# A change to a kernel

A Trainium2 kernel in Tile for eight cores. Each change is traced through the code before it is run; then its result is given, and at the end why.

## The inputs

From the reference program:

~~~python
D_MODEL = 1024
BATCH = 1
SEQ = 256
DEPTH = 2
D_MIX = D_MODEL
D_POOL = D_MIX // 2
D_HGRN = D_MIX - D_POOL
POOL_WINDOWS = (2, 4, 8, 16)
N_POOL_GROUPS = len(POOL_WINDOWS)
POOL_GROUP_DIM = D_POOL // N_POOL_GROUPS
HGRN_HEADS = 4
HGRN_HEAD_DIM = D_HGRN // HGRN_HEADS
CHUNK = 64
D_IN = D_POOL + 4 * D_HGRN
D_FF = ((8 * D_MODEL // 3 + 127) // 128) * 128
ALPHA = (2.0 * DEPTH) ** 0.25
BETA = (8.0 * DEPTH) ** -0.25
LN_EPS = 1e-5
RMS_EPS = 1e-6
kernel_name = "macaron_pool_hgrn2_deepnorm_hybrid"
_drawn_inputs = setup_float32
def setup_float32(seed: int = 0) -> dict:
    key = jax.random.key(0)
    ks = jax.random.split(key, 16)
    nrm = jax.random.normal
    f32 = jnp.float32
    x = nrm(ks[0], (BATCH, SEQ, D_MODEL), f32)
    w_in = nrm(ks[1], (DEPTH, D_MODEL, D_IN), f32) * D_MODEL ** -0.5
    pool_w = nrm(ks[2], (DEPTH, N_POOL_GROUPS, POOL_GROUP_DIM, POOL_GROUP_DIM), f32) * POOL_GROUP_DIM ** -0.5
    pool_scale = 1.0 + 0.02 * nrm(ks[3], (DEPTH, D_POOL), f32)
    lb_param = 0.5 * nrm(ks[4], (DEPTH, D_HGRN), f32)
    hgrn_norm_g = 1.0 + 0.02 * nrm(ks[5], (DEPTH, HGRN_HEAD_DIM), f32)
    w_out = nrm(ks[6], (DEPTH, D_MIX, D_MODEL), f32) * (D_MIX ** -0.5 * BETA)
    ffn1_gate = nrm(ks[7], (DEPTH, D_MODEL, D_FF), f32) * D_MODEL ** -0.5
    ffn1_up = nrm(ks[8], (DEPTH, D_MODEL, D_FF), f32) * D_MODEL ** -0.5
    ffn1_down = nrm(ks[9], (DEPTH, D_FF, D_MODEL), f32) * (D_FF ** -0.5 * BETA)
    ffn2_gate = nrm(ks[10], (DEPTH, D_MODEL, D_FF), f32) * D_MODEL ** -0.5
    ffn2_up = nrm(ks[11], (DEPTH, D_MODEL, D_FF), f32) * D_MODEL ** -0.5
    ffn2_down = nrm(ks[12], (DEPTH, D_FF, D_MODEL), f32) * (D_FF ** -0.5 * BETA)
    ln_g = 1.0 + 0.02 * nrm(ks[13], (DEPTH, 3, D_MODEL), f32)
    ln_b = 0.02 * nrm(ks[14], (DEPTH, 3, D_MODEL), f32)
    return {"x": x, "w_in": w_in, "pool_w": pool_w, "pool_scale": pool_scale, "lb_param": lb_param,
            "hgrn_norm_g": hgrn_norm_g, "w_out": w_out, "ffn1_gate": ffn1_gate, "ffn1_up": ffn1_up,
            "ffn1_down": ffn1_down, "ffn2_gate": ffn2_gate, "ffn2_up": ffn2_up, "ffn2_down": ffn2_down,
            "ln_g": ln_g, "ln_b": ln_b}
def setup_float32(seed=0):
    import zlib
    import numpy as np
    out = dict(_drawn_inputs(seed))
    spreads = {}
    factors = {'pool_scale': 8.0, 'hgrn_norm_g': 8.0}
    for name, (base, spread) in spreads.items():
        noise = np.random.default_rng([zlib.crc32(name.encode()), seed]).standard_normal(out[name].shape)
        drawn = base * np.exp(spread * noise) if base else spread * noise
        out[name] = __import__('jax').numpy.asarray(drawn.astype(out[name].dtype))
    for name, factor in factors.items():
        out[name] = (out[name] * factor).astype(out[name].dtype)
    return out
def setup_inputs():
    return {k: jnp.asarray(v).astype(jnp.bfloat16) for k, v in setup_float32(0).items()}
~~~

## The kernel

This version passes the check below. Parts that the changes do not touch are left out, as marked.

~~~python
import ml_dtypes
import numpy as np
from concourse import mybir
import concourse.bass as bass
AF = mybir.ActivationFunctionType
ALU = mybir.AluOpType
BF = mybir.dt.bfloat16
F32 = mybir.dt.float32
I32 = mybir.dt.int32
ET = mybir.EngineType
GROUPS = [list(range(8))]
ALPHA = 4.0 ** 0.25
ALPHA_HI = float(np.float32(ALPHA).astype(ml_dtypes.bfloat16))
ALPHA_LO = ALPHA - ALPHA_HI
LN_EPS = 1e-5
RMS_EPS = 1e-6
FCH = [(0, 128), (128, 128), (256, 96)]
NLEV = 6
DEFER = ((0, 1), (0, 2), (1, 0), (1, 1))
AG_LOADS = {(0, 0, 0): 2.2, (0, 0, 1): 3.2, (0, 1, 0): 3.2, (1, 0, 1): 2.2, (1, 1, 0): 3.2}
def input_shard_spec():
    ax = ("core_a", "core_b", "hbm")
    col = (None, None, ax)
    row = (None, ax, None)
    return {
        "ffn1_gate": col, "ffn1_up": col, "ffn1_down": row,
        "ffn2_gate": col, "ffn2_up": col, "ffn2_down": row,
    }
# ... lines 29 to 42 left out
def _stat_table():
    b = np.kron(np.eye(16), np.ones((8, 8))) / 1024
    eps = np.zeros((128, 2))
    eps[:, 1] = LN_EPS
    return np.concatenate([b, eps], 1).astype(np.float32)
def _pool_table():
    out = np.zeros((4, 128, 3, 128), np.float32)
    for g, w in enumerate((2, 4, 8, 16)):
        m = np.zeros((256, 256), np.float32)
        for t in range(256):
            lo = max(0, t - w + 1)
            m[lo:t + 1, t] = 1.0 / min(t + 1, w)
            m[t, t] -= 1.0
        out[g, :, 0] = m[:128, :128]
        out[g, :, 1] = m[128:, 128:]
        out[g, :, 2] = m[:128, 128:]
    return out.reshape(4 * 128, 3 * 128).astype(ml_dtypes.bfloat16)
def kernel(tc, ins, outs):
    nc = tc.nc
    V, A, P, T = nc.vector, nc.scalar, nc.gpsimd, nc.tensor
# ... lines 63 to 70 left out
    with st:
        sb = st.enter_context(tc.sbuf_pool(name="sb", bufs=1))
        wk = st.enter_context(tc.sbuf_pool(name="wk", bufs=1))
        ps = st.enter_context(tc.psum_pool(name="ps", bufs=2))
        ps1 = st.enter_context(tc.psum_pool(name="ps1", bufs=1))
        NC = 128 * 7 + NLEV * 32
        cst = sb.tile([128, NC], BF, name="cst")
# ... lines 78 to 83 left out
        stt = sb.tile([128, 130], F32, name="stt")
        sumb, epsc = stt[:, 0:128], stt[:, 128:130]
        zero = sb.tile([128, 512], BF, name="zero")
        V.memset(zero[:], 0.0)
        pm = sb.tile([128, 3, 128], BF, name="pm")
        vec = sb.tile([128, 128], BF, name="vec")
        xin = sb.tile([128, 2, 1024], BF, name="xin")
        xv = ins["x"][0].rearrange("(h t) d -> t h d", h=2)
        dummy = sb.tile([128, 8], BF, name="dummy")
# ... lines 93 to 96 left out
        W, loads = {}, []
        def ld(cost, out, in_, name=""):
            loads.append((cost, out, in_, name))
        def load_ffn(l, f):
            wg = sb.tile([128, 8, 352], BF, name=f"wg{l}{f}")
            wu = sb.tile([128, 8, 352], BF, name=f"wu{l}{f}")
            wd = sb.tile([128, 3, 1024], BF, name=f"wd{l}{f}")
            g = ins[f"ffn{f}_gate"][l].rearrange("(k p) f -> p k f", p=128)
            u = ins[f"ffn{f}_up"][l].rearrange("(k p) f -> p k f", p=128)
            def down():
                d = ins[f"ffn{f}_down"][l]
                for k in range(2):
                    ld(0.8, wd[:, k, :], d[128 * k:128 * k + 128, :], f"wd{l}{f}")
                ld(0.6, wd[0:96, 2, :], d[256:352, :], f"wd{l}{f}")
# ... lines 111 to 121 left out
        def load_mix(l):
            w = ins["w_in"][l].rearrange("(k p) f -> p k f", p=128)
            wf = sb.tile([128, 8, 128], BF, name=f"wf{l}")
            wq = sb.tile([128, 8, 128], BF, name=f"wq{l}")
            wsg = sb.tile([128, 8, 64], BF, name=f"wsg{l}")
            wvu = sb.tile([128, 8, 256], BF, name=f"wvu{l}")
            wo = sb.tile([128, 1024], BF, name=f"wo{l}")
            pw = sb.tile([128, 64], BF, name=f"pw{l}")
# ... lines 130 to 142 left out
        def after(i, dep):
            tc.add_manual_dep(i.ins, dep.ins.name, mybir.DependencyInfo(
                mybir.DependencyClass.Sync, mybir.DependencyReason.DATA), reason="pace")
        def issue(us, dep=None):
            while loads and us > 0:
                cost, out, in_, _ = loads.pop(0)
                i = nc.sync.dma_start(out=out, in_=in_)
                if dep is not None:
                    after(i, dep)
                us -= cost
        load_ffn(0, 1)
        issue(100)
        def late_consts():
            nc.scalar.dma_start(out=cst[:, 128:NC], in_=ctab[:, 128:NC])
            nc.scalar.dma_start(out=stt[:], in_=stab[:, :])
            nc.scalar.dma_start(out=vec[0:48, :], in_=ins["ln_g"].rearrange("l i (q f) -> (l i q) f", q=8))
            nc.scalar.dma_start(out=vec[48:96, :], in_=ins["ln_b"].rearrange("l i (q f) -> (l i q) f", q=8))
            nc.scalar.dma_start(out=vec[96:98, :], in_=ins["lb_param"][:, bass.ds(head * 128, 128)])
            nc.scalar.dma_start(out=vec[98:100, 0:64], in_=ins["hgrn_norm_g"][:, bass.ds((pid % 2) * 64, 64)])
            nc.scalar.dma_start(out=vec[98:100, 64:128], in_=ins["pool_scale"][:, bass.ds(pid * 64, 64)])
# ... lines 163 to 166 left out
        at = [i for i, x in enumerate(loads) if x[3] == "wd02"][-1] + 1
# ... lines 168 to 171 left out
        vecT = sb.tile([128, 128], F32, name="vecT")
        lbt = sb.tile([128, 2], F32, name="lbt")
        lbc = sb.tile([128, 2], F32, name="lbc")
        bTb = sb.tile([128, 48], BF, name="bTb")
        bcen = sb.tile([128, 6, 8], F32, name="bcen")
        k375 = sb.tile([1, 1], F32, name="k375")
        V.memset(k375[:], 0.375)
        gtab = {}
        def setup_vec():
            p = ps1.tile([128, 512], F32, tag="z", name="vps")
# ... lines 182 to 197 left out
        def setup_tab(cols):
            p = ps1.tile([128, 512], F32, tag="z", name="vps")
            for j, col in enumerate(cols):
                sel = sb.tile([128, 128], BF, name=f"sel{col}")
                P.tensor_copy(sel[:].rearrange("p (t q) -> p t q", q=8), erep(col))
                T.matmul(p[:, 128 * j:128 * j + 128], sel[:], vec[:], start=True, stop=True)
            t = sb.tile([128, len(cols), 128], BF, name=f"gtab{cols[0]}")
            A.copy(t[:].rearrange("p a b -> p (a b)"), p[:, 0:128 * len(cols)])
            for j, col in enumerate(cols):
                gtab[col] = t[:, j, :]
        def erep(col):
            return eye[:, col:col + 8].unsqueeze(1).broadcast_to([128, 16, 8])
        wm = {}
        for h in range(2):
            for i in range(8):
                n = max(64 >> i, 1)
                t = sb.tile([128, n, 4], F32, name=f"wm{h}_{i}")
# ... lines 215 to 217 left out
        for h in range(2):
            t = sb.tile([128, 128], BF, name=f"sbig{h}")
# ... lines 220 to 222 left out
        def load_x(h):
            xT[h] = sb.tile([128, 128, 8], BF, name=f"xT0{h}")
            for q4 in range(2):
                p = ps1.tile([128, 512], F32, tag="z", name="xps") if q4 == 0 else ps.tile([128, 512], F32, tag="dn", name="xps", bufs=3)
# ... lines 227 to 229 left out
                for j in range(2):
# ... lines 231 to 233 left out
                    if q4:
                        V.tensor_copy(dst, src)
                    else:
                        A.copy(dst, src)
            xown[h] = sb.tile([128, 128], BF, name=f"xo0{h}")
            P.tensor_copy(xown[h][:], xT[h][:].rearrange("p t q -> p (t q)")[:, bass.ds(pid * 128, 128)])
        def filler(n):
            warm = ps.tile([128, 512], F32, tag="dn", name="warm", bufs=3)
            for _ in range(n):
                T.matmul(warm[:], zero[:, 0:128], zero[:], start=True, stop=True)
        sent, mark, late = {}, {}, {}
        def rsqrt(y, v, n, h):
            a = wk.tile([128, 3, n], F32, tag=f"rsa{h}", name="rsa")
            V.tensor_scalar(y.bitcast(I32), v.bitcast(I32), -0.5, float(0x5F3759DF), op0=ALU.mult, op1=ALU.add)
            V.tensor_tensor(a[:, 0, :], y, v, op=ALU.mult)
            V.tensor_tensor(a[:, 1, :], a[:, 0, :], y, op=ALU.mult)
            V.scalar_tensor_tensor(a[:, 2, :], a[:, 1, :], -10.0 / 3, a[:, 1, :], op0=ALU.add, op1=ALU.mult)
            V.scalar_tensor_tensor(y, a[:, 2, :], 5.0, y, op0=ALU.add, op1=ALU.mult)
        def bq(ap):
            return ap.unsqueeze(2).broadcast_to([128, 16, 8])
        cen = []
        def row_mean(w, n, anchor):
            nm = sb.tile([128, 1], F32, name="nm%d" % mark.setdefault("nm", 0))
            mark["nm"] += 1
            after(A.activation(xin[0:n, 0, :], w, AF.Copy, scale=-1.0 / 1024, accum_out=nm[0:n, :]), anchor)
            cen.append((w, nm[0:n, :]))
        def center(anchor):
            while cen:
                w, nm = cen.pop(0)
                after(V.tensor_scalar(w, w, nm, None, op0=ALU.add), anchor)
        def x1d(cc, k, l, i, h, ident):
            recv = bufs["rv", l, i, h]
            ag = cc.sems[2 * k + 1]
            z = ps1.tile([128, 512], F32, tag="z", name="z")
            T.matmul(z[:, 0:128], alpha_hi, xown[h][:], start=True, stop=False)
            T.matmul(z[:, 0:128], alpha_lo, xown[h][:], start=False, stop=False)
            for r in range(8):
                T.matmul(z[:, 0:128], recv[:, r, :], ident, start=False, stop=(r == 7))
            zz = sb.tile([128, 2, 128], BF, name=f"zz{l}{i}{h}")
            col = (l * 3 + i) * 8
            gb = vecT[:, col:col + 8].unsqueeze(1).broadcast_to([128, 16, 8])
            op = V.tensor_tensor(zz[:, 0, :].rearrange("p (t q) -> p t q", q=8),
                                 z[:, 0:128].rearrange("p (t q) -> p t q", q=8), gb, op=ALU.mult)
            A.activation(zz[:, 1, :], z[:, 0:128], AF.Square)
            xt = bufs["ag", l, i, h]
            inc = cc.remote_dma_broadcast_einops(xt[:, 0:128, :].rearrange("p (r t) q -> p r (t q)", r=8), zz[:, 0, :], remote_sem=ag,
                                                 repeat="R p f -> S p R f")
            cc.wait_inc(ag, inc, acquire=[xt[:, 0:128, :]])
            xT[h] = xt
            issue(AG_LOADS.get((l, i, h), 0), op)
            sent[h] = (z, zz)
        def x2d(cc, k, l, i, h):
            sem = cc.sems[24 + k]
            z, zz = sent[h]
            zz4 = zz[:].rearrange("p a (t q) -> p a t q", q=8)
            sv = z[:, 128:160].rearrange("p (a t) -> p a t", a=2)
            for q in range(8):
                T.matmul(sv, ones_d, zz4[:, :, :, q], start=(q == 0), stop=(q == 7))
            v = wk.tile([128, 16], F32, tag=f"vd{h}", name="vd")
            m1 = wk.tile([128, 16], F32, tag=f"m1{h}", name="m1")
            rr = sb.tile([128, 16], F32, name=f"rr{l}{i}{h}")
            V.tensor_scalar(v[:], z[:, 144:160], LN_EPS, None, op0=ALU.add)
            rsqrt(rr[:], v[:], 16, h)
            rb = bufs["rs", l, i, h]
            inc = cc.remote_dma_broadcast_einops(rb[:, 0:128].rearrange("p (r t) -> p r t", r=8), rr[:], remote_sem=sem,
                                                 repeat="R p f -> S p R f")
            cc.wait_inc(sem, inc, acquire=[rb[:, 0:128]])
            A.copy(m1[:], z[:, 128:144])
            late[h] = (l, i, zz, m1, rr)
        def x3d(h, anchor):
            l, i, zz, m1, rr = late.pop(h)
            xo = sb.tile([128, 128], BF, name=f"xo{l}{i}{h}")
            c = wk.tile([128, 16, 8], F32, tag=f"c{h}", name="c")
            c2 = wk.tile([128, 16, 8], F32, tag=f"c2{h}", name="c2")
            pc = P.tensor_tensor(c[:], zz[:, 0, :].rearrange("p (t q) -> p t q", q=8), bq(m1[:]), op=ALU.subtract)
            after(pc, anchor)
            r2 = wk.tile([128, 16], F32, tag=f"r2{h}", name="r2")
            A.activation(r2[:], rr[:], AF.Copy, scale=0.375)
            P.tensor_tensor(c2[:], c[:], bq(r2[:]), op=ALU.mult)
            P.tensor_tensor(xo[:].rearrange("p (t q) -> p t q", q=8), c2[:],
                            bcen[:, l * 3 + i, :].unsqueeze(1).broadcast_to([128, 16, 8]), op=ALU.add)
            xown[h] = xo
        def send(cc, k, l, i, h, part):
            recv = bufs["rv", l, i, h]
            inc = cc.remote_dma_broadcast_einops(recv[:], part[:], remote_sem=cc.sems[2 * k],
                                                 rearrange="R (S t) (q f) -> S (t q) R f", sizes=dict(S=8, q=8))
            cc.wait_inc(cc.sems[2 * k], inc, acquire=[recv[:]])
        def x1(l, i, h, ident):
            recv = bufs["rv", l, i, h]
            z = ps1.tile([128, 512], F32, tag="z", name="z")
            T.matmul(z[:, 0:128], xown[h][:], alpha_hi, start=True, stop=False)
            T.matmul(z[:, 0:128], xown[h][:], alpha_lo, start=False, stop=False)
            for r in range(8):
                T.matmul(z[:, 0:128], ident, recv[:, r, :], start=False, stop=(r == 7))
            st = wk.tile([128, 2], F32, tag=f"st{h}", name="st")
            jk = wk.tile([128, 128], BF, tag=f"jk{h}", name="jk")
            A.activation(jk[:], z[:, 0:128], AF.Copy, accum_out=st[:, 0:1])
            A.activation(jk[:], z[:, 0:128], AF.Square, accum_out=st[:, 1:2])
            sent[h] = (z, st)
        def x2a(l, i, h):
            z, st = sent[h]
            T.matmul(z[:, 128:130], sumb, st[:], start=True, stop=True)
            mb = wk.tile([128, 2], F32, tag=f"mb{h}", name="mb")
            v = wk.tile([128, 1], F32, tag=f"var{h}", name="var")
            rstd = wk.tile([128, 1], F32, tag=f"rs{h}", name="lnr")
            z3 = wk.tile([128, 128], F32, tag=f"z3{h}", name="z3")
# ... lines 340 to 345 left out
        def x2b(cc, k, l, i, h):
# ... lines 347 to 349 left out
            xo = sb.tile([128, 128], BF, name=f"xo{l}{i}{h}")
# ... lines 351 to 356 left out
            else:
                zn = wk.tile([128, 128], BF, tag=f"zn{h}", name="zn")
                V.tensor_scalar(zn[:], z3[:], rstd[:], None, op0=ALU.mult)
                T.matmul(s[:, 256:384], vec[:], erep(col), start=True, stop=False)
                T.matmul(s[:, 256:384], zn[:], eye, start=False, stop=True)
                last_op = V.tensor_copy(xo[:], s[:, 256:384])
                xt = bufs["ag", l, i, h]
# ... lines 364 to 368 left out
                xc = sb.tile([128, 128], BF, name=f"xc{h}")
                V.tensor_tensor(xc[:].rearrange("p (t q) -> p t q", q=8), xo[:].rearrange("p (t q) -> p t q", q=8),
                                bq(s[:, 384:400]), op=ALU.subtract)
                xT[h], xown[h] = xt, xc
            issue(AG_LOADS.get((l, i, h), 0), last_op)
        def evac(part, c, dn):
            o = part[:, c * 256:(c + 1) * 256]
            return V.tensor_copy(o, dn[:, 0:256]) if c == 2 else A.copy(o, dn[:, 0:256])
        def ffn(cc, k, l, f, h):
            wg, wu, wd = W[l, f]
            i = 0 if f == 1 else 2
            hT = wk.tile([128, 3, 128], BF, tag=f"hT{h}", name="hT")
            x = xT[h]
            gus = [None] * 3
            def mm(j, a, ks):
                o, n = FCH[j]
                for q in ks:
                    nt = x.shape[1]
                    T.matmul(gus[j][0:n, a, 0:nt] if first else gus[j][a][0:n, 0:nt], (wg, wu)[a][:, q, o:o + n], x[:, :, q], start=(q == 0), stop=(q == 7))
            first = (l, f) == (0, 1)
            if not first:
                bl, bi = (l, 1) if f == 2 else (l - 1, 2)
                rb = bufs["rs", bl, bi, h]
            sgs = {}
            def act(j, a=0):
                n = FCH[j][1]
                sg = wk.tile([128, 128], BF, tag=f"sg{h}{j}", name="sg")
                if first:
                    A.activation(sg[0:n, :], gus[j][0:n, 0, 0:128], AF.Silu)
                    V.tensor_tensor(hT[0:n, j, :], gus[j][0:n, 1, 0:128], sg[0:n, :], op=ALU.mult)
                    return
                if a == 0:
                    gn = wk.tile([128, 129], F32, tag=f"gn{h}{j % 2}", name="gn")
                    V.scalar_tensor_tensor(gn[0:n, :], gus[j][0][0:n, :], 0.375, rb[0:n, :], op0=ALU.mult, op1=ALU.mult)
                    A.activation(sg[0:n, :], gn[0:n, 0:128], AF.Silu, bias=gn[0:n, 128:129])
                    sgs[j] = sg
                else:
                    un = wk.tile([128, 129], F32, tag=f"un{h}{j % 2}", name="un")
                    V.scalar_tensor_tensor(un[0:n, :], gus[j][1][0:n, :], 0.375, rb[0:n, :], op0=ALU.mult, op1=ALU.mult)
                    e = V.scalar_tensor_tensor(hT[0:n, j, :], un[0:n, 0:128], un[0:n, 128:129], sgs[j][0:n, :],
                                               op0=ALU.add, op1=ALU.mult)
                    if j == 1:
                        x3d(h, e)
            for j in range(3):
                if first:
                    gus[j] = ps.tile([128, 2, 129], F32, tag=("gu", "dn")[h], name="gu", bufs=(4, 3)[h])
                if not first:
                    gus[j] = [ps.tile([128, 129], F32, tag="gu", name="gu", bufs=4) for _ in range(2)]
                    mm(j, 0, range(4))
                    yield
                    mm(j, 0, range(4, 8))
                    act(j, 0)
                    yield
                    mm(j, 1, range(4))
                    yield
                    mm(j, 1, range(4, 8))
                    act(j, 1)
                    yield
            if first:
                for a in range(2):
                    for ks in (range(0, 4), range(4, 8)):
                        for j in range(3):
                            mm(j, a, ks)
                    yield
                for j in range(3):
                    act(j)
            part = wk.tile([128, 1024], BF, tag=f"part{h}", name="part")
            dns = {}
            def down(c, js):
                if c not in dns:
                    dns[c] = ps.tile([128, 512], F32, tag="dn", name="dn", bufs=3)
                for j in js:
                    n = FCH[j][1]
                    T.matmul(dns[c][:, 0:256], hT[0:n, j, :], wd[0:n, j, c * 256:(c + 1) * 256], start=(j == 0), stop=(j == 2))
                return evac(part, c, dns[c]) if 2 in js else None
            down(0, (0, 1))
            down(1, (0, 1))
            down(0, (2,))
            down(1, (2,))
            if not first:
                yield
            down(2, (0, 1, 2))
            e = down(3, (0, 1, 2))
            send(cc, k, l, i, h, part)
            issue((2.4, 2.9)[h] if first else 3.4, e)
            center(e)
            yield
            if (l, i) in DEFER:
                x1d(cc, k, l, i, h, half_eye)
                yield
                x2d(cc, k, l, i, h)
            else:
                x1(l, i, h, half_eye)
                yield
                x2a(l, i, h)
            yield
            if (l, i) not in DEFER:
                x2b(cc, k, l, i, h)
            yield
        carry = {}
        def mixer_bias(l):
            wf, wq, wsg, wvu, wo, pw = W[l, "m"]
            col = l * 24
            p = ps.tile([128, 512], F32, tag="dn", name="bvp", bufs=3)
            for q in range(8):
                T.matmul(p[:, 0:256], bTb[:, col + q:col + q + 1].broadcast_to([128, 128]), wvu[:, q, :], start=(q == 0), stop=(q == 7))
            bvu = sb.tile([128, 256], BF, name="bvu")
            A.copy(bvu[:], p[:, 0:256])
            return bvu
        def mixer(cc, k, l, h):
            wf, wq, wsg, wvu, wo, pw = W[l, "m"]
            x = xT[h]
            nt = x.shape[1]
            QA = wk.tile([128, 9, 128], BF, tag=f"QA{h}", name="QA")
            KB = wk.tile([128, 8, 128], BF, tag=f"KB{h}", name="KB")
            fp = ps.tile([128, 2, 129], F32, tag="gu", name="fp", bufs=4)
            for q in range(8):
                T.matmul(fp[:, 0, 0:nt], wf[:, q, :], x[:, :, q], start=(q == 0), stop=(q == 7))
            for q in range(8):
                T.matmul(fp[:, 1, 0:nt], wq[:, q, :], x[:, :, q], start=(q == 0), stop=(q == 7))
            th = wk.tile([128, 128], F32, tag=f"th{h}", name="th")
            if l == 0:
                A.activation(th[:], fp[:, 0, 0:128], AF.Tanh, scale=0.5)
            else:
                bm = wk.tile([128, 2], F32, tag=f"bm{h}", name="bm")
                rb = bufs["rs", l, 0, h]
                fn = wk.tile([128, 3, 129], F32, tag=f"fn{h}", name="fn")
                V.scalar_tensor_tensor(fn[:, 0, :], fp[:, 0, :], 0.375, rb[:], op0=ALU.mult, op1=ALU.mult)
                A.activation(bm[:, 0:1], fn[:, 0, 128:129], AF.Copy, scale=0.5)
                A.activation(th[:], fn[:, 0, 0:128], AF.Tanh, scale=0.5, bias=bm[:, 0:1])
            fg = wm[h, 0][:, :, 1:3]
            th3 = th[:].rearrange("p (n e) -> p n e", e=2)
            kb3 = KB[:, 0, :]
            if l == 0:
                V.tensor_scalar(fg, th3, 0.5, 0.5, op0=ALU.mult, op1=ALU.add)
                V.tensor_scalar(kb3, th[:], -0.5, 0.5, op0=ALU.mult, op1=ALU.add)
            else:
                kf = wk.tile([128, 128], F32, tag=f"kf{h}", name="kf")
                V.tensor_scalar(fg, th3, lbc[:, 0:1], lbc[:, 1:2], op0=ALU.mult, op1=ALU.add)
                V.tensor_scalar(kf[:], th[:], -1.0, 1.0, op0=ALU.mult, op1=ALU.add)
                V.tensor_tensor(kb3, kf[:], lbc[:, 0:1].to_broadcast([128, 128]), op=ALU.mult)
            if l == 0:
                A.activation(QA[:, 0, :], fp[:, 1, 0:128], AF.Copy, scale=128.0 ** -0.5)
            else:
                V.scalar_tensor_tensor(fn[:, 1, :], fp[:, 1, :], 0.375, rb[:], op0=ALU.mult, op1=ALU.mult)
                A.activation(bm[:, 1:2], fn[:, 1, 128:129], AF.Copy, scale=128.0 ** -0.5)
                A.activation(QA[:, 0, :], fn[:, 1, 0:128], AF.Identity, scale=128.0 ** -0.5, bias=bm[:, 1:2])
            V.tensor_tensor(QA[:, 1, :].rearrange("p (n e) -> p n e", e=2), QA[:, 0, :].rearrange("p (n e) -> p n e", e=2), fg, op=ALU.mult)
            def levels(lo, hi):
                for i in range(lo, hi):
                    m = 1 << i
                    w = wm[h, i]
                    n = 64 >> i
                    if i < 6:
                        wn = wm[h, i + 1]
                        V.tensor_tensor(wn[:, :, 1:3], w[:, :, 1].rearrange("p (n e) -> p n e", e=2),
                                        w[:, :, 2].rearrange("p (n e) -> p n e", e=2), op=ALU.mult)
                    sh = [128, n, 2, m]
                    def v4(tile, lev):
                        return tile[:, lev, :].rearrange("p (n e m) -> p n e m", e=2, m=m)
                    if i < 6 or h == 1:
                        mark["lv"] = V.tensor_tensor(v4(QA, i + 2), v4(QA, i + 1), w[:, :, 0:2].unsqueeze(3).broadcast_to(sh), op=ALU.mult)
                    if i < 6 or h == 0:
                        P.tensor_tensor(v4(KB, i + 1), v4(KB, i), w[:, :, 2:4].unsqueeze(3).broadcast_to(sh), op=ALU.mult)
            levels(0, 1)
            yield
            levels(1, 3)
            yield
            gp = ps.tile([128, 2, 129], F32, tag="gu", name="gp", bufs=4)
            for q in range(8):
                T.matmul(gp[0:64, 0, 0:nt], wsg[:, q, :], x[:, :, q], start=(q == 0), stop=(q == 7))
            sg = wk.tile([128, 128], BF, tag=f"sgm{h}", name="sgm")
            if l == 0:
                A.activation(sg[0:64, :], gp[0:64, 0, 0:128], AF.Silu)
            else:
                V.scalar_tensor_tensor(fn[0:64, 2, :], gp[0:64, 0, :], 0.375, rb[0:64, :], op0=ALU.mult, op1=ALU.mult)
                A.activation(sg[0:64, :], fn[0:64, 2, 0:128], AF.Silu, bias=fn[0:64, 2, 128:129])
            yield
            vp = ps.tile([128, 512], F32, tag="dn", name="vp", bufs=3)
            for q in range(8):
                T.matmul(vp[:, 0:256], x[:, 0:128, q], wvu[:, q, :], start=(q == 0), stop=(q == 7))
            vu = wk.tile([128, 256], BF, tag=f"vu{h}", name="vu")
            if l == 0:
                A.copy(vu[:], vp[:, 0:256])
            else:
                T.matmul(vp[:, 256:257], rb[0:1, 0:128], k375[:], start=True, stop=True)
                rc = wk.tile([128, 1], F32, tag=f"rc{h}", name="rc")
                V.tensor_copy(rc[:], vp[:, 256:257])
                if h == 0:
                    W["bvu"] = mixer_bias(l)
                bvu = W["bvu"]
                V.scalar_tensor_tensor(vu[:], vp[:, 0:256], rc[:], bvu[:], op0=ALU.mult, op1=ALU.add)
            if h == 0:
                row_mean(wo[:], 128, mark["lv"])
            levels(3, 5)
            yield
            pp = ps.tile([128, 2, 129], F32, tag="gu", name="pp", bufs=4)
            T.matmul(pp[:, 0, 0:128], vu[:, 128:256], pm[:, h, :], start=True, stop=(h == 0))
            if h == 1:
                T.matmul(pp[:, 0, 0:128], carry["vu"][:, 128:256], pm[:, 2, :], start=False, stop=True)
            pt = wk.tile([128, 128], BF, tag=f"pt{h}", name="pt")
            A.copy(pt[:], pp[:, 0, 0:128])
            levels(5, 7)
            center(mark["lv"])
            yield
            T.matmul(pp[64:128, 1, 0:128], pw[:], pt[:], start=True, stop=True)
            yT = wk.tile([128, 128], BF, tag=f"yT{h}", name="yT")
            A.activation(yT[64:128, :], pp[64:128, 1, 0:128], AF.Copy, scale=vecT[64:128, 98 + l:99 + l])
            yield
            sp = ps.tile([128, NLEV, 32], F32, tag="dn", name="sp", bufs=3)
            for lv in range(NLEV):
                for b in range(4):
                    c = slice(32 * b, 32 * b + 32)
                    T.matmul(sp[c, lv, :], KB[:, max(lv - 1, 0), c], QA[:, lv, c], start=True, stop=True)
            sm = wk.tile([128, NLEV, 32], BF, tag=f"sm{h}", name="sm")
            V.tensor_tensor(sm[:].rearrange("p l t -> p (l t)"), sp[:].rearrange("p l t -> p (l t)"), msk, op=ALU.mult)
            sd = wk.tile([128, 32], F32, tag=f"sd{h}", name="sd")
            V.tensor_reduce(sd[:], sm[:].rearrange("p l t -> p t l"), axis=mybir.AxisListType.X, op=ALU.add)
            sx = wk.tile([128, 128], BF, tag=f"sx{h}", name="sx")
            sxop = V.tensor_tensor(sx[:].rearrange("p (a t) -> p a t", a=4), sd[:].unsqueeze(1).broadcast_to([128, 4, 32]),
                            blk.rearrange("p (a t) -> p a t", a=4), op=ALU.mult)
            bp = ps.tile([128, 4, 128], F32, tag="dn", name="bp", bufs=3)
            T.matmul(bp[0:32, 0, 32:64], KB[:, 5, 0:32], QA[:, 6, 32:64], start=True, stop=True)
            T.matmul(bp[64:96, 0, 96:128], KB[:, 5, 64:96], QA[:, 6, 96:128], start=True, stop=True)
            T.matmul(bp[0:64, 0, 64:128], KB[:, 6, 0:64], QA[:, 7, 64:128], start=True, stop=True)
# ... lines 594 to 596 left out
            if h == 1:
                T.matmul(bp[:, 1, :], carry["k"], QA[:, 8, :], start=True, stop=True)
                sc = wk.tile([128, 128], BF, tag="sc", name="sc")
                A.copy(sc[:], bp[:, 1, :])
            yield
            op = ps.tile([128, 2, 129], F32, tag="gu", name="op", bufs=4)
            T.matmul(op[:, 0, 0:128], vu[:, 0:128], sbig[h][:], start=True, stop=False)
            if h == 1:
                T.matmul(op[:, 0, 0:128], carry["vu"][:, 0:128], sc[:], start=False, stop=False)
            T.matmul(op[:, 0, 0:128], vu[:, 0:128], sx[:], start=False, stop=True)
            if h == 0:
                carry["k"], carry["vu"] = KB[:, 7, :], vu
            o2 = wk.tile([128, 128], BF, tag=f"o2{h}", name="o2")
            A.activation(o2[:], op[:, 0, 0:128], AF.Square)
            rs = bp[:].rearrange("p a t -> p (a t)")
            filler(1)
            T.matmul(rs[:, 256:257], o2[:], ones1[:, 0:1], start=True, stop=True)
            rv = wk.tile([128, 1], F32, tag=f"rvv{h}", name="rvv")
            V.tensor_scalar(rv[:], rs[:, 256:257], 1.0 / 128, RMS_EPS, op0=ALU.mult, op1=ALU.add)
            rstd = wk.tile([128, 1], F32, tag=f"rstd{h}", name="rstd")
            P.tensor_tensor(rstd[:], rv[:], mhalf[:], op=ALU.pow)
            og = wk.tile([128, 128], BF, tag=f"og{h}", name="og")
            V.scalar_tensor_tensor(og[0:64, :], op[0:64, 0, 0:128], vecT[0:64, 98 + l:99 + l], sg[0:64, :], op0=ALU.mult, op1=ALU.mult)
            dg = wk.tile([128, 128], BF, tag=f"dg{h}", name="dg")
            V.tensor_tensor(dg[:], eye, rstd[:].to_broadcast([128, 128]), op=ALU.mult)
            yield
            T.matmul(rs[0:64, 384:512], ones1[:, 0:64], dg[:], start=True, stop=True)
            V.tensor_tensor(yT[0:64, :], og[0:64, :], rs[0:64, 384:512], op=ALU.mult)
            yield
            part = wk.tile([128, 1024], BF, tag=f"part{h}", name="part")
            for c in range(4):
                dn = ps.tile([128, 512], F32, tag="dn", name="dn", bufs=3)
                T.matmul(dn[:, 0:256], yT[:], wo[:, c * 256:(c + 1) * 256], start=True, stop=True)
                e = evac(part, c, dn)
            send(cc, k, l, 1, h, part)
            if (l, h) == (0, 0):
                for j, (o, n) in enumerate(FCH):
                    row_mean(W[0, 2][2][0:n, j, :], n, e)
            center(e) if h else None
            if (l, h) == (0, 1):
                for j, (o, n) in enumerate(FCH):
                    row_mean(W[1, 1][2][0:n, j, :], n, e)
            issue(3.4, e)
            yield
            x1d(cc, k, l, 1, h, eye)
            yield
            x2d(cc, k, l, 1, h)
            yield
            yield
        bufs = {}
        for l, i in DEFER:
            for h in range(2):
                bufs["rs", l, i, h] = sb.tile([128, 129], F32, name=f"rb{l}{i}{h}")
                V.memset(bufs["rs", l, i, h][:, 128:129], 1.0 / 0.375)
        for l in range(2):
            for i in range(3):
                for h in range(2):
                    bufs["rv", l, i, h] = sb.tile([128, 8, 128], BF, name=f"rv{l}{i}{h}")
                    if (l, i) == (1, 2):
                        bufs["ag", l, i, h] = sb.tile([128, 1024], BF, name=f"nat{h}")
                    else:
                        bufs["ag", l, i, h] = sb.tile([128, 129 if (l, i) in DEFER else 128, 8], BF, name=f"xT{l}{i}{h}")
        mhalf = sb.tile([128, 1], F32, name="mhalf")
        V.memset(mhalf[:], -0.5)
        with tc.collective(replica_groups=GROUPS, sems=36, shared_outs=[b[:, 0:128] if b.shape[1] == 129 else b[:] for b in bufs.values()]) as cc, \
                tc.manual_schedule(engines={ET.PE}):
            def go(g, n=1):
                for _ in range(n):
                    next(g)
            def tail(new, old, n=None):
                if n is None:
                    go(new, 12); go(old)
                    go(new); go(old)
                    go(new); go(old)
                else:
                    go(new, n); go(old)
                    go(new, 3); go(old)
                    go(new, 10 - n); go(old)
                    go(new)
            filler(7)
            load_x(0)
            fa, fb = ffn(cc, 0, 0, 1, 0), ffn(cc, 1, 0, 1, 1)
            go(fa)
            load_x(1)
# ... lines 681 to 684 left out
            setup_tab((0, 40, 88))
            go(fb)
            go(fa)
            go(fb)
            filler(1)
            go(fa)
            filler(2)
            go(fa)
            filler(5)
            go(fa)
            filler(4)
            for l in range(2):
                if l == 1:
                    fb = ffn(cc, 7, l, 1, 1)
                    tail(fb, fa)
                ma = mixer(cc, 6 * l + 2, l, 0)
                mb = mixer(cc, 6 * l + 3, l, 1)
                go(ma, 3)
                go(fb)
                go(ma)
                go(fb)
                go(ma)
                if l == 0:
                    filler(2)
                    go(fb)
                    go(ma, 2)
                    filler(3)
                    go(ma)
                    go(mb, 3)
                    go(ma, 2)
                    go(mb, 3)
                    filler(2)
                    go(ma)
                    go(mb)
                    go(ma)
                    filler(2)
                    go(mb)
                    filler(2)
                    go(mb, 2)
                else:
                    go(mb, 3)
                    go(ma, 2)
                    go(mb)
                    go(ma)
                    go(mb)
                    x3d(0, mark["lv"])
                    x3d(1, mark["lv"])
                    filler(3)
                    go(ma, 2)
                    go(mb, 2)
                    filler(3)
                    go(mb)
                    filler(2)
                    go(ma)
                    go(mb)
                    go(ma)
                    go(mb)
                fa = ffn(cc, 6 * l + 4, l, 2, 0)
                tail(fa, mb)
                fb = ffn(cc, 6 * l + 5, l, 2, 1)
                tail(fb, fa, 5 if l else None)
                if l == 0:
                    fa = ffn(cc, 6, 1, 1, 0)
                    tail(fa, fb)
                else:
                    go(fb, 3)
~~~

## The check

Each version is built for the chip and then run in the instruction-level simulator with its race detector on. The run must end, and the outputs must be finite and agree with the reference within bounds. A version can fail by a data race, a semaphore race, a deadlock, NaN or inf, wrong values, a read of memory that it has not written, or a refusal by the build. The simulator fills memory that was never written with NaN and refuses most reads of bytes that still belong to an earlier tile. Tile gives a tile its slot at its first write; tiles of one tag take their slots in the order in which the code first writes them, while other ready work may be reordered; a deadlock over slots is found when the kernel is built.

## Change 1, to the kernel above

~~~diff
--- before.py
+++ after.py
@@ -252,15 +252,15 @@
         def bq(ap):
             return ap.unsqueeze(2).broadcast_to([128, 16, 8])
         cen = []
-        def row_mean(w, n, anchor):
+        def row_mean(w, n):
             nm = sb.tile([128, 1], F32, name="nm%d" % mark.setdefault("nm", 0))
             mark["nm"] += 1
-            after(A.activation(xin[0:n, 0, :], w, AF.Copy, scale=-1.0 / 1024, accum_out=nm[0:n, :]), anchor)
+            A.activation(xin[0:n, 0, :], w, AF.Copy, scale=-1.0 / 1024, accum_out=nm[0:n, :])
             cen.append((w, nm[0:n, :]))
-        def center(anchor):
+        def center():
             while cen:
                 w, nm = cen.pop(0)
-                after(V.tensor_scalar(w, w, nm, None, op0=ALU.add), anchor)
+                V.tensor_scalar(w, w, nm, None, op0=ALU.add)
         def x1d(cc, k, l, i, h, ident):
             recv = bufs["rv", l, i, h]
             ag = cc.sems[2 * k + 1]
@@ -300,13 +300,12 @@
             cc.wait_inc(sem, inc, acquire=[rb[:, 0:128]])
             A.copy(m1[:], z[:, 128:144])
             late[h] = (l, i, zz, m1, rr)
-        def x3d(h, anchor):
+        def x3d(h):
             l, i, zz, m1, rr = late.pop(h)
             xo = sb.tile([128, 128], BF, name=f"xo{l}{i}{h}")
             c = wk.tile([128, 16, 8], F32, tag=f"c{h}", name="c")
             c2 = wk.tile([128, 16, 8], F32, tag=f"c2{h}", name="c2")
-            pc = P.tensor_tensor(c[:], zz[:, 0, :].rearrange("p (t q) -> p t q", q=8), bq(m1[:]), op=ALU.subtract)
-            after(pc, anchor)
+            P.tensor_tensor(c[:], zz[:, 0, :].rearrange("p (t q) -> p t q", q=8), bq(m1[:]), op=ALU.subtract)
             r2 = wk.tile([128, 16], F32, tag=f"r2{h}", name="r2")
             A.activation(r2[:], rr[:], AF.Copy, scale=0.375)
             P.tensor_tensor(c2[:], c[:], bq(r2[:]), op=ALU.mult)
@@ -371,9 +370,9 @@
                                 bq(s[:, 384:400]), op=ALU.subtract)
                 xT[h], xown[h] = xt, xc
             issue(AG_LOADS.get((l, i, h), 0), last_op)
-        def evac(part, c, dn):
+        def evac(part, c, dn, dve=False):
             o = part[:, c * 256:(c + 1) * 256]
-            return V.tensor_copy(o, dn[:, 0:256]) if c == 2 else A.copy(o, dn[:, 0:256])
+            return V.tensor_copy(o, dn[:, 0:256]) if dve else A.copy(o, dn[:, 0:256])
         def ffn(cc, k, l, f, h):
             wg, wu, wd = W[l, f]
             i = 0 if f == 1 else 2
@@ -408,7 +407,7 @@
                     e = V.scalar_tensor_tensor(hT[0:n, j, :], un[0:n, 0:128], un[0:n, 128:129], sgs[j][0:n, :],
                                                op0=ALU.add, op1=ALU.mult)
                     if j == 1:
-                        x3d(h, e)
+                        x3d(h)
             for j in range(3):
                 if first:
                     gus[j] = ps.tile([128, 2, 129], F32, tag=("gu", "dn")[h], name="gu", bufs=(4, 3)[h])
@@ -451,7 +450,7 @@
             e = down(3, (0, 1, 2))
             send(cc, k, l, i, h, part)
             issue((2.4, 2.9)[h] if first else 3.4, e)
-            center(e)
+            center()
             yield
             if (l, i) in DEFER:
                 x1d(cc, k, l, i, h, half_eye)
@@ -489,6 +488,7 @@
             th = wk.tile([128, 128], F32, tag=f"th{h}", name="th")
             if l == 0:
                 A.activation(th[:], fp[:, 0, 0:128], AF.Tanh, scale=0.5)
+                A.activation(QA[:, 0, :], fp[:, 1, 0:128], AF.Copy, scale=128.0 ** -0.5)
             else:
                 bm = wk.tile([128, 2], F32, tag=f"bm{h}", name="bm")
                 rb = bufs["rs", l, 0, h]
@@ -496,24 +496,23 @@
                 V.scalar_tensor_tensor(fn[:, 0, :], fp[:, 0, :], 0.375, rb[:], op0=ALU.mult, op1=ALU.mult)
                 A.activation(bm[:, 0:1], fn[:, 0, 128:129], AF.Copy, scale=0.5)
                 A.activation(th[:], fn[:, 0, 0:128], AF.Tanh, scale=0.5, bias=bm[:, 0:1])
+                V.scalar_tensor_tensor(fn[:, 1, :], fp[:, 1, :], 0.375, rb[:], op0=ALU.mult, op1=ALU.mult)
+                A.activation(bm[:, 1:2], fn[:, 1, 128:129], AF.Copy, scale=128.0 ** -0.5)
+                A.activation(QA[:, 0, :], fn[:, 1, 0:128], AF.Identity, scale=128.0 ** -0.5, bias=bm[:, 1:2])
+            yield
             fg = wm[h, 0][:, :, 1:3]
             th3 = th[:].rearrange("p (n e) -> p n e", e=2)
             kb3 = KB[:, 0, :]
             if l == 0:
+                V.tensor_scalar(kb3, th[:], -0.5, 0.5, op0=ALU.mult, op1=ALU.add)
                 V.tensor_scalar(fg, th3, 0.5, 0.5, op0=ALU.mult, op1=ALU.add)
-                V.tensor_scalar(kb3, th[:], -0.5, 0.5, op0=ALU.mult, op1=ALU.add)
             else:
                 kf = wk.tile([128, 128], F32, tag=f"kf{h}", name="kf")
+                V.tensor_scalar(kf[:], th[:], -1.0, 1.0, op0=ALU.mult, op1=ALU.add)
                 V.tensor_scalar(fg, th3, lbc[:, 0:1], lbc[:, 1:2], op0=ALU.mult, op1=ALU.add)
-                V.tensor_scalar(kf[:], th[:], -1.0, 1.0, op0=ALU.mult, op1=ALU.add)
                 V.tensor_tensor(kb3, kf[:], lbc[:, 0:1].to_broadcast([128, 128]), op=ALU.mult)
-            if l == 0:
-                A.activation(QA[:, 0, :], fp[:, 1, 0:128], AF.Copy, scale=128.0 ** -0.5)
-            else:
-                V.scalar_tensor_tensor(fn[:, 1, :], fp[:, 1, :], 0.375, rb[:], op0=ALU.mult, op1=ALU.mult)
-                A.activation(bm[:, 1:2], fn[:, 1, 128:129], AF.Copy, scale=128.0 ** -0.5)
-                A.activation(QA[:, 0, :], fn[:, 1, 0:128], AF.Identity, scale=128.0 ** -0.5, bias=bm[:, 1:2])
             V.tensor_tensor(QA[:, 1, :].rearrange("p (n e) -> p n e", e=2), QA[:, 0, :].rearrange("p (n e) -> p n e", e=2), fg, op=ALU.mult)
+            yield
             def levels(lo, hi):
                 for i in range(lo, hi):
                     m = 1 << i
@@ -530,10 +529,6 @@
                         mark["lv"] = V.tensor_tensor(v4(QA, i + 2), v4(QA, i + 1), w[:, :, 0:2].unsqueeze(3).broadcast_to(sh), op=ALU.mult)
                     if i < 6 or h == 0:
                         P.tensor_tensor(v4(KB, i + 1), v4(KB, i), w[:, :, 2:4].unsqueeze(3).broadcast_to(sh), op=ALU.mult)
-            levels(0, 1)
-            yield
-            levels(1, 3)
-            yield
             gp = ps.tile([128, 2, 129], F32, tag="gu", name="gp", bufs=4)
             for q in range(8):
                 T.matmul(gp[0:64, 0, 0:nt], wsg[:, q, :], x[:, :, q], start=(q == 0), stop=(q == 7))
@@ -559,7 +554,10 @@
                 bvu = W["bvu"]
                 V.scalar_tensor_tensor(vu[:], vp[:, 0:256], rc[:], bvu[:], op0=ALU.mult, op1=ALU.add)
             if h == 0:
-                row_mean(wo[:], 128, mark["lv"])
+                row_mean(wo[:], 128)
+            yield
+            levels(0, 3)
+            yield
             levels(3, 5)
             yield
             pp = ps.tile([128, 2, 129], F32, tag="gu", name="pp", bufs=4)
@@ -568,8 +566,9 @@
                 T.matmul(pp[:, 0, 0:128], carry["vu"][:, 128:256], pm[:, 2, :], start=False, stop=True)
             pt = wk.tile([128, 128], BF, tag=f"pt{h}", name="pt")
             A.copy(pt[:], pp[:, 0, 0:128])
+            yield
             levels(5, 7)
-            center(mark["lv"])
+            center()
             yield
             T.matmul(pp[64:128, 1, 0:128], pw[:], pt[:], start=True, stop=True)
             yT = wk.tile([128, 128], BF, tag=f"yT{h}", name="yT")
@@ -617,9 +616,9 @@
             P.tensor_tensor(rstd[:], rv[:], mhalf[:], op=ALU.pow)
             og = wk.tile([128, 128], BF, tag=f"og{h}", name="og")
             V.scalar_tensor_tensor(og[0:64, :], op[0:64, 0, 0:128], vecT[0:64, 98 + l:99 + l], sg[0:64, :], op0=ALU.mult, op1=ALU.mult)
+            yield
             dg = wk.tile([128, 128], BF, tag=f"dg{h}", name="dg")
             V.tensor_tensor(dg[:], eye, rstd[:].to_broadcast([128, 128]), op=ALU.mult)
-            yield
             T.matmul(rs[0:64, 384:512], ones1[:, 0:64], dg[:], start=True, stop=True)
             V.tensor_tensor(yT[0:64, :], og[0:64, :], rs[0:64, 384:512], op=ALU.mult)
             yield
@@ -627,15 +626,15 @@
             for c in range(4):
                 dn = ps.tile([128, 512], F32, tag="dn", name="dn", bufs=3)
                 T.matmul(dn[:, 0:256], yT[:], wo[:, c * 256:(c + 1) * 256], start=True, stop=True)
-                e = evac(part, c, dn)
+                e = evac(part, c, dn, c % 2 == 1)
             send(cc, k, l, 1, h, part)
             if (l, h) == (0, 0):
                 for j, (o, n) in enumerate(FCH):
-                    row_mean(W[0, 2][2][0:n, j, :], n, e)
-            center(e) if h else None
+                    row_mean(W[0, 2][2][0:n, j, :], n)
+            center() if h else None
             if (l, h) == (0, 1):
                 for j, (o, n) in enumerate(FCH):
-                    row_mean(W[1, 1][2][0:n, j, :], n, e)
+                    row_mean(W[1, 1][2][0:n, j, :], n)
             issue(3.4, e)
             yield
             x1d(cc, k, l, 1, h, eye)
@@ -659,7 +658,7 @@
         mhalf = sb.tile([128, 1], F32, name="mhalf")
         V.memset(mhalf[:], -0.5)
         with tc.collective(replica_groups=GROUPS, sems=36, shared_outs=[b[:, 0:128] if b.shape[1] == 129 else b[:] for b in bufs.values()]) as cc, \
-                tc.manual_schedule(engines={ET.PE}):
+                tc.manual_schedule(engines={ET.PE, ET.DVE, ET.Activation, ET.Pool}):
             def go(g, n=1):
                 for _ in range(n):
                     next(g)
@@ -699,46 +698,36 @@
                     tail(fb, fa)
                 ma = mixer(cc, 6 * l + 2, l, 0)
                 mb = mixer(cc, 6 * l + 3, l, 1)
-                go(ma, 3)
-                go(fb)
-                go(ma)
-                go(fb)
-                go(ma)
+                go(ma, 3); go(fb)
+                go(ma, 3); go(fb)
+                go(ma, 2)
                 if l == 0:
-                    filler(2)
                     go(fb)
                     go(ma, 2)
-                    filler(3)
+                    filler(2)
+                    go(ma)
+                    go(mb, 3); go(ma)
+                    go(mb); go(ma)
+                    go(mb, 5)
+                    filler(2)
+                    go(ma)
+                    go(mb); go(ma)
+                    go(mb)
+                else:
+                    go(mb); go(ma, 2)
+                    go(mb, 2)
                     go(ma)
                     go(mb, 3)
-                    go(ma, 2)
-                    go(mb, 3)
                     filler(2)
-                    go(ma)
-                    go(mb)
-                    go(ma)
-                    filler(2)
-                    go(mb)
-                    filler(2)
-                    go(mb, 2)
-                else:
-                    go(mb, 3)
-                    go(ma, 2)
-                    go(mb)
-                    go(ma)
-                    go(mb)
-                    x3d(0, mark["lv"])
-                    x3d(1, mark["lv"])
-                    filler(3)
                     go(ma, 2)
                     go(mb, 2)
-                    filler(3)
-                    go(mb)
+                    x3d(0)
+                    x3d(1)
+                    go(mb, 2)
                     filler(2)
-                    go(ma)
-                    go(mb)
-                    go(ma)
-                    go(mb)
+                    go(ma); go(mb); go(ma)
+                filler(3)
+                go(mb, 2)
                 fa = ffn(cc, 6 * l + 4, l, 2, 0)
                 tail(fa, mb)
                 fb = ffn(cc, 6 * l + 5, l, 2, 1)
~~~

### Trace

1. Hunks in order.
- `row_mean`, `center`, `x3d`: the `anchor` argument and its `after` edges go.
- `evac`: gains `dve=False`. The ffn's four copies all become `A.copy`; the mixer passes `c % 2 == 1`.
- mixer: the QA[0] work moves before a new yield, `levels(0, 3)` moves after the vp segment, and yields are added around pt, og and dg. Touches QA, KB, wm, fn and tags gu and dn.
- `tc.manual_schedule(engines={ET.PE, ET.DVE, ET.Activation, ET.Pool})`: was PE only.
- driver: the `go` and `filler` order of both mixer blocks changes.

2. Signatures. The printed callers `row_mean(wo[:], 128)`, both FCH loops, the three `center()` and the three `x3d` calls match the new forms. `e` is still returned for c=3 and feeds `issue`. The removed `after` edges were tagged "pace". Data edges on wd, wo and zz come from tile accesses, so nothing is left unordered.

3. Mixer yields, counted anew: 1 fp/QA0, 2 fg/kb3/QA1, 3 gp, 4 vp, 5 levels 0-2, 6 levels 3-4, 7 pp/pt, 8 levels 5-6 and center, 9 yT, 10 sp/bp, 11 op/og, 12 dg/rs, 13 send, 14 x1d, 15 x2d, 16 end.
l=0: ma takes 3+3+2+2+1+1+1+1+1 = 15, and mb takes 3+1+5+1+1+2 = 13.
l=1: ma takes 8+2+1+2+1+1 = 15, and mb takes 1+2+3+2+2+1+2 = 13.
`tail(fa, mb)` then gives mb 14, 15 and 16. The counts fit.

4. Are carried values written before use? `carry` is set in ma segment 11. mb first reads it in segment 7: at l=0 mb starts after ma 11; at l=1 mb 7 follows ma 13. `W["bvu"]` is set in ma 4, before mb 4. `x3d(0)` and `x3d(1)` come before ma 14 and mb 14, which read `xown`. KB[0] (segment 2) precedes `levels(0, 3)` (segment 5). All closed by position.

5. Operands: `V.tensor_copy` from PSUM dn to SBUF part is legal on VectorE, and `A.copy` from PSUM is legal on ScalarE. Pool touches only SBUF in the moved lines.

6. Slots in the mixers. The z tile of `x1d` lives until `x2d`. ma 14 and 15 enclose only mb 10 or mb 11, neither of which writes z. The tag dn has 3 slots. bp of ma is held over segments 10 to 12, and at l=1 a warm tile, vp of mb and another warm tile come between. Each of those ends its use at once, and slots come from a free pool, so two stay available. pp holds one of four gu slots. No block here.

7. The wider schedule also binds the prologue, which the diff does not edit. Four of its lines (681 to 684) are left out, so the positions of fa and fb must be derived. A first ffn has yields: 1 (a=0), 2 (a=1), 3 (act, down, send), 4 x1, 5 x2a, 6 x2b, and a seventh `next` would raise StopIteration.
Printed `go(fa)`: one before `load_x(1)` and four after `setup_tab`, making 5. The l=0 mixer needs the `xT[0]` that x2b sets, so the omitted lines hold exactly one.
Printed `go(fb)`: two after `setup_tab`, three in the l=0 block, making 5. mb needs fb's x2b, so again exactly one is omitted.

8. The printed run after `setup_tab` is therefore fb 2, fa 3, fb 3, filler(1), fa 4, filler(2), fa 5, filler(5), fa 6. x1, x2a and x2b of fa fall on the fillers as expected.

9. Which dn tiles are live when fa 3 begins? For h=1 the line `gus[j] = ps.tile([128, 2, 129], F32, tag=("gu", "dn")[h], name="gu", bufs=(4, 3)[h])` gives fb three tiles of tag dn. All three are first written in fb 1 (`for j in range(3): mm(j, a, ks)` at a=0) and written again in fb 2. They are read only in `act(j)`, in fb 3. So all 3 dn slots belong to fb's gu tiles throughout fa 3.

10. fa 3 by engine:
- ACT: three Silu on fa's gu tiles (tag gu, ready), then `A.copy` of dns[0], [1], [2], [3].
- DVE: three multiplies into hT.
- PE: `down(0, (0, 1))` first-writes dns[0], tag dn, and needs a fourth dn slot.
fb 3 follows: ACT runs `A.activation(sg[0:n, :], gus[j][0:n, 0, 0:128], AF.Silu)`, and DVE multiplies `gus[j][0:n, 1, 0:128]` by sg.

11. Can the slot be freed? It needs fb's act(0): the Silu on ACT and the DVE multiply after it. Neither depends on any later PE work, since fb 2's matmuls are already ahead on PE. With only PE in manual order, ACT and DVE could take fb's act while PE stood at dns[0], so the slot opened.
With ET.Activation in the manual set, ACT keeps code order. fb's Silu stands behind `A.copy(part, dns[0])`. That copy waits for PE's `down(0, ...)`, which waits for a dn slot, which waits for fb's Silu. The cycle is closed.

12. Does `evac` offer a way round? c=0 was `A.copy` before and is now, and the ffn passes no `dve`. So the first evacuation sits on ACT in either form. Could the matmul write another slot? Tag dn has bufs=3, the z and gu tags have their own slots, and dn tiles take slots in the order of their first writes. No fourth slot exists.

13. Cross-core waits: every `wait_inc` follows its own broadcast in code order, and each (l, i, h) has its own buffers. Program order is a valid order there, and no second cycle appears.

14. Weighing: the mixer reordering is consistent in counts, data and slots. The certain fault is the prologue, where fa's down tiles need a dn slot while fb's three gu tiles hold all of them and their ACT reads are now fixed behind fa's evacuations. It holds on every schedule, because PE and ACT are both pinned, and the build is where a cycle over slots is found. The one inference is the position of the omitted `go` calls, which the yield counts fix. The forecast is a deadlock reported when the kernel is built.

Verdict before the run: it deadlocks (chance of passing: 8 in 100).

### Result

The version deadlocked.

~~~text
concourse.bass_interp.DeadlockException: Deadlock detected!
Tile dn_451 (needed by I-452, InstMatmult from kernel.py::441) is waiting for a slot of tag 'dn' (without tag= or offset=, a tile's tag is its name) of pool 'ps' (bufs=3); all of that tag's slots are held by gu_329, gu_330, gu_331.
If the tiles on a line above must be live at the same time, raise bufs= for their tag or give some of them another tag.
Core 0, ins I-453, InstMatmult from kernel.py::441 deadlocked waiting for instruction I-452, InstMatmult from kernel.py::441 to start in instruction I-453
Core 0, ins I-455, InstMatmult from kernel.py::441 deadlocked waiting for instruction I-453, InstMatmult from kernel.py::441 to start in instruction I-455
Core 0, ins I-458, InstTensorCopy from kernel.py::375 deadlocked waiting for instruction I-457, InstMatmult from kernel.py::441 to complete in instruction I-458
Core 0, ins I-459, InstMatmult from kernel.py::441 deadlocked waiting for instruction I-456, InstMatmult from kernels/tile
~~~

## Trying a fix

Steps 9 to 11 found this: `gu_329`, `gu_330` and `gu_331` are fb's three tiles on `dn`; `dn_451`, needed by I-452, is fa's `dns[0]`; I-458 is its evacuation, waiting for I-457. A repair must put fb's `act` reads between fa's `act` and fa's `down`.

~~~diff
--- before.py
+++ after.py
@@ -432,4 +432,5 @@
                 for j in range(3):
                     act(j)
+                yield
             part = wk.tile([128, 1024], BF, tag=f"part{h}", name="part")
             dns = {}
@@ -683,4 +684,6 @@
             go(fa)
             setup_tab((0, 40, 88))
+            go(fb)
+            go(fa)
             go(fb)
             go(fa)
~~~

Both Silu groups and their multiplies now precede the first down tile in code order, so the three `dn` slots open before PE needs one. Each first ffn gains one yield and one `go`, leaving later positions and the order of the sends unchanged. In the mixers, `z`, `gu` and `dn` stay within their slots in code order. The chief risk lies in the left-out lines and in a later fault that the first stop hid. Chance of passing: 85 in 100.

The patched version passed the check.

The pass confirms the order, though it was not run on a chip. The patch cures the fault and keeps the change, but `fa`'s `down` and send now stand behind `fb`'s `act`. "must put fb's `act` reads between" is too strong: on ScalarE the Silus need only precede `fa`'s first evacuation, and no VectorE instruction ahead of `fb`'s multiplies depends on `fa`'s `down` tiles. Swapping `go(fa)` and `go(fb)` before `filler(1)` is another place, untested.

## Why change 1 failed

The rule that decides the case is that a tile's first write waits for a free slot of its tag, and a slot is freed only by the last use of the tile that holds it; the message states the wait. Before the change only `ET.PE` was fixed, so ScalarE and VectorE could run `fb`'s `act` early, although the code placed it late, and free the slots.

On a chip. The build stops while the instructions are being ordered, so no program exists and nothing reaches a chip.

The trace in hindsight. Steps 9 to 12 decided it, and they hold.

The counts recompute: six yields in a first ffn before the patch, 15 `go` steps of `ma` and 13 of `mb` in each layer before `tail(fa, mb)`, and five printed calls each of the first `fa` and the first `fb`.

Steps 7 and 8 inferred one left-out `go(fa)` and one left-out `go(fb)`; the message agrees with that, and so does the patched version, which adds one yield and one printed call for each. Step 13's word "every" also covers the partly left-out `x2b`, so it rested on unseen lines. The failing build did not settle the mixer slots and waits of steps 3 to 6 and 13, but the patched version keeps those lines unchanged and passes, which bears out their conclusions.

When a change adds engines to a manual schedule or reorders code under one, recheck code order at each shared tag: the last uses that free its slots must precede, on those of their own engines whose order the schedule fixes, any instruction that depends on the next tile that needs one of those slots, including in code that the diff does not edit.
